# A change to a kernel

A Trainium2 kernel in raw Bass. Each change is traced through the code before it is run; then its result is given, and at the end why.

## The inputs

From the reference program:

~~~python
D_MODEL = 1024
BATCH = 1
SEQ = 512
DEPTH = 2
GRID_W = 64
CTX_LEN = 256
MIX_WIDTH = D_MODEL
F_GROUPS = 4
F_CH = MIX_WIDTH // 2 // F_GROUPS
F_WIDTH = F_GROUPS * F_CH
H_DIFF = 4
DH = MIX_WIDTH // 2 // H_DIFF // 2
DV = 2 * DH
QK_WIDTH = H_DIFF * 2 * DH
ATT_WIDTH = H_DIFF * DV
F0 = 0
Q0 = F0 + F_WIDTH
K0 = Q0 + QK_WIDTH
V0 = K0 + QK_WIDTH
G0 = V0 + ATT_WIDTH
EVEN_IN = G0 + MIX_WIDTH
CONV_WIDTH = MIX_WIDTH
CONV_K = 3
ODD_IN = 4 * CONV_WIDTH
N_EVEN = (DEPTH + 1) // 2
N_ODD = DEPTH // 2
ROPE_BASE = 10000.0
Q_BLOCK = 128
EPS = 1e-6
ATTN_SCALE = DH ** -0.5
HEAD_DIM = 64
A_HEADS = 8
A_KV = 2
B_HEADS = 8
B_KV = 2
C_HEADS = 16
D_FF = 2816
WINDOW = 128
NA_KH = 8
NA_KW = 16
ROPE_THETA = 10000.0
EVEN_IN_2 = (A_HEADS + 2 * A_KV + B_HEADS + 2 * B_KV) * HEAD_DIM
EVEN_OUT = (A_HEADS + B_HEADS) * HEAD_DIM
ODD_IN_2 = 3 * C_HEADS * HEAD_DIM
ODD_OUT = C_HEADS * HEAD_DIM
NEG_INF = -1e30
_drawn_inputs = setup_inputs
def setup_inputs(seed=0):
    out = dict(first_inputs(seed))
    for name, value in second_inputs(seed + 1).items():
        if name != "x":
            out[name + "_2"] = value
    return out
def setup_inputs(seed=0):
    import zlib
    import numpy as np
    out = dict(_drawn_inputs(seed))
    spreads = {}
    factors = {'even_q_norm': 8.0,
     'even_k_norm': 8.0,
     'even_lambda_q1': 8.0,
     'even_subln': 6.927,
     'mix_norm_2': 2.692,
     'a_q_norm_2': 8.0,
     'a_k_norm_2': 8.0,
     'b_sink_2': 64.0,
     'c_rel_bias_2': 7.107}
    for name, (base, spread) in spreads.items():
        noise = np.random.default_rng([zlib.crc32(name.encode()), seed]).standard_normal(out[name].shape)
        drawn = base * np.exp(spread * noise) if base else spread * noise
        out[name] = __import__('jax').numpy.asarray(drawn.astype(out[name].dtype))
    for name, factor in factors.items():
        out[name] = (out[name] * factor).astype(out[name].dtype)
    return out
~~~

## The kernel

This version passes the check below. Parts that the changes do not touch are left out, as marked.

~~~python
import math
from contextlib import ExitStack
import concourse.bass as bass
from concourse import mybir
import numpy as np
P = 128
F32 = mybir.dt.float32
F32R = mybir.dt.float32r
ALU = mybir.AluOpType
ACT = mybir.ActivationFunctionType
AX = mybir.AxisListType
D = 1024
# ... lines 13 to 21 left out
KT = D // P
# ... lines 23 to 64 left out
def calls_before(c, what):
    return sum(1 for x in CALLS[:c] if (x[2] is not None if what == "norm" else x[4]))
# ... lines 67 to 69 left out
def build(nc, wstream, vecs, lams, xt, ctxt, cmat, rope, dft, wmask, nmask, nbias, out):
    with ExitStack() as ctx:
# ... lines 72 to 89 left out
        pb = ctx.enter_context(nc.psum_tensor("pb", [P, 8, 512], F32))
        ident, ones, bones, rot_axial, rot_1d = (mat[:, i, :] for i in range(5))
        sq = [nb[:, 0, :], nb[:, 1, :]]
        acc, sd, rstd = nb[:, 2, :], nb[:, 3, :], nb[:, 4, :]
# ... lines 94 to 152 left out
        s_still = sem("still_zero")
        s_split = sem("w_split")
        s_group = sem("groups_multiplied")
        s_ada = sem("ada_groups_multiplied")
        s_ev = sem("banks_evacuated")
        s_ld = {n: sem("loaded_" + n) for n in ("vec", "mat", "x", "ctx", "rope", "dft", "dftc", "x2", "wmask", "lams",
                                                 "nmask")}
        s_nb = [sem(f"loaded_bias{b}") for b in range(2)]
        s_dve = sem("dve_chain")
        s_csil = sem("c_silu")
        s_par = sem("params_ready")
        s_dft_hi, s_dft_lo = sem("dft_hi"), sem("dft_lo")
        s_fu_hi = sem("fourier_u_hi")
        s_f1, s_f2 = sem("fourier_step1"), sem("fourier_step2")
        s_fab_hi, s_fab_lo = sem("fourier_ab_hi"), sem("fourier_ab_lo")
        s_fo = sem("fourier_out")
        s_qsq, s_qss, s_qrot = sem("qk_square"), sem("qk_sums"), sem("qk_rotated")
        s_qrs, s_qm, s_qhi, s_qlo = sem("qk_rstd"), sem("qk_done"), sem("qk_hi"), sem("qk_lo")
        s_qcx = sem("k_ctx_evacuated")
        s_qgain = sem("qk_gained")
        s_vhi, s_vlo, s_vt = sem("v_hi"), sem("v_lo"), sem("v_turned")
        s_row = sem("modulation_rows")
        s_turned = sem("modulation_turned")
        s_czero = sem("c_windows_zeroed")
        s_cwin = sem("c_window_written")
        s_fold = sem("fold_matrix_written")
        s_zero = sem("band_corners_zeroed")
        s_lam = sem("lambda_exp")
        s_accp, s_csum, s_rcol = sem("n6_sums_by_column"), sem("n6_column_sums"), sem("n6_column_roots")
        s_eps, s_qms, s_table = sem("n3_eps_row"), sem("qk_means"), sem("tables_scaled")
        at = {n: sem("attn_" + n) for n in ("s", "mx", "e", "r", "p0", "p", "t", "hi", "lo", "o", "ob", "osq", "oss",
                                            "oln", "ors", "y", "yhi", "ylo", "dg", "oad", "c")}
        bt = {n: sem("attn2_" + n) for n in ("s", "mx", "e", "sink", "r", "p", "t", "hi", "lo", "o", "yhi", "ylo")}
        ct = {n: sem("attn3_" + n) for n in ("s", "mx", "e", "p", "t", "hi", "lo", "o", "yhi", "ylo", "qk_hi", "bm", "r")}
        ht = {n: sem("conv_" + n) for n in ("s", "yhi", "ylo")}
        ft = {n: sem("ffn_" + n) for n in ("s", "a", "ahi", "alo")}
        NORMS = ["n0", "n0c", "n1", "n2", "n3", "n4", "n5", "n6x", "n6", "n7", "n8"]
        ns = {n: sem(f"norm_{n}") for n in ("sq", "acc", "ss", "ln", "rs", "t", "hi", "lo")}
        s_out = sem("stored")
        TILE0, tiles = {}, 0
        for name, n in [("gate_in", 8), ("fourier", 4), ("k", 4), ("q", 4), ("v", 4), ("even_out", 8),
                        ("odd_in", 32), ("odd_out", 8), ("ffn0", 52), ("even2", 12), ("even2_out", 8),
                        ("ffn1", 52), ("ffn2", 52), ("odd2_v", 8), ("odd2_qk", 16), ("odd2_out", 8),
                        ("ffn3", 52)]:
            TILE0[name] = tiles
            tiles += n
        FFN_X = {"ffn0": "n2", "ffn1": "n4", "ffn2": "n5", "ffn3": "n7"}
# ... lines 200 to 211 stand in the diff
        block = ctx.enter_context(nc.Block())
        def xtile(m):
            return x[:, m, :] if isinstance(m, int) else x[:, bass.ds(m, 1), :].rearrange("p o n -> p (o n)")
        def tile(a, m):
            return a[:, m, :] if isinstance(m, int) else a[:, bass.ds(m, 1), :].rearrange("p o n -> p (o n)")
        def by_column(ap):
            return ap.rearrange("p (r c) -> p c r", c=GRID_W)
        def col_order(ap):
            return ap.rearrange("p (c r) -> p c r", r=ROWS)
        @block.sync
        def _(sp):
            def free(seg, back, t=0):
                if seg.startswith("ada"):
                    base = 0 if seg == "ada0" else COUNT["ada0"]
                    sp.wait_ge(s_ada, t * RAW + (base + back + 1))
                else:
                    sp.wait_ge(s_split, t * RAW + (SPL0[seg] + back + 1))
            def load(g, j):
                src = wstream[g] if isinstance(g, int) else wstream[bass.ds(g, 1)].rearrange("o p c -> p (o c)")
                sp.dma_start(raw[:, j, :], src).then_inc(s_raw[j], 16)
            for n, (seg, groups) in enumerate(SEGMENTS):
                order = EVEN2 if seg == "even2" else range(groups)
                for j in range(RAW):
                    if n > 0:
                        before, many = SEGMENTS[n - 1]
                        free(before, many - RAW + j)
                    load(RAW0[seg] + order[j], j)
                if seg == "even2":
                    for i in range(RAW, groups):
                        free(seg, i - RAW)
                        load(RAW0[seg] + order[i], i % RAW)
                elif groups > RAW:
                    with sp.Fori(1, groups // RAW) as t:
                        for j in range(RAW):
                            free(seg, j - RAW, t)
                            load(t * RAW + (RAW0[seg] + j), j)
        @block.gpsimd
        def _(pool):
            pool.memset(still[:, :], 0.0).then_inc(s_still, 1)
            pool.wait_ge(s_still, 1)
            def split(g, n, t=0, guard=True):
                j = n % RAW
                pool.wait_ge(s_raw[j], t * 16 + 16 * (g // RAW + 1))
                if guard:
                    pool.wait_ge(s_group, t * RAW + (n - SPLIT + 1))
                pool.tensor_tensor(still[:, 0:1], still[:, 1:2], still[:, 2:3], ALU.add)
                pool.tensor_scalar(w_hi[:, n % SPLIT, :], raw[:, j, :], 1.0, 1.0, ALU.mult, ALU.mult)\
# ... lines 259 to 300 left out
            for seg, groups in SEGMENTS:
# ... lines 302 to 350 left out
                if seg == "odd2_qk":
# ... lines 352 to 354 left out
                    pool.wait_ge(ns["lo"], norm0("n6", "lo") + KT)
                    for w in range(32):
                        bias_mask(w)
                        i = 3 if w == 0 else (w + 7) // 2
                        if (w == 0 or w % 2 == 1) and i < groups:
                            split(g0 + i, n0 + i)
                        if w in (25, 27):
                            split(RAW0["odd2_out"] + (w - 25) // 2, SPL0["odd2_out"] + (w - 25) // 2)
                    continue
                if seg == "odd2_out":
                    for i in range(2, groups):
                        split(g0 + i, n0 + i)
                    continue
                for j in range(RAW):
                    split(g0 + j, n0 + j, guard=n0 + j >= SPLIT)
                if groups > RAW:
                    with pool.Fori(1, groups // RAW) as t:
                        for j in range(RAW):
                            split(g0 + j, n0 + j, t)
        @block.tensor
        def _(pe):
            def arrived(n, t=0):
                pe.wait_ge(s_split, t + (n + 1))
            def bank_free(tile_no, t=0):
                if not (isinstance(t, int) and tile_no + t < 4):
                    pe.wait_ge(s_ev, t + (tile_no - 3))
            def group(bank, n, rhs, ready=None, t=0, kn=KT, k0=0, first=True, last=True,
                      middle=None):
                arrived(n, t)
                for k in range(kn):
                    if middle and k == kn // 2:
                        middle()
                    if ready:
                        ready(k0 + k)
                    for i, (a, b) in enumerate(PASSES):
                        mm = pe.matmul(pb[:, bank, :], W[a][:, n % SPLIT, k * P:(k + 1) * P], rhs(b, k0 + k),
                                       start=(first and k == 0 and i == 0),
                                       stop=(last and k == kn - 1 and i == 2))
                mm.then_inc(s_group, 1)
            def two_groups(tile_no, n, rhs, ready):
                for i in range(2):
                    bank_free(tile_no + i)
                    arrived(n + i)
                steps = [(i, k) for k in range(KT // 2) for i in range(2)]
                steps += [(i, k) for i in range(2) for k in range(KT // 2, KT)]
                for i, k in steps:
                    ready(k)
                    for q, (a, b) in enumerate(PASSES):
                        mm = pe.matmul(pb[:, i, :], W[a][:, (n + i) % SPLIT, k * P:(k + 1) * P], rhs(b, k),
# ... lines 404 to 409 stand in the diff
            def h_ready(norm, part="lo"):
                return lambda k: pe.wait_ge(ns[part], norm0(norm, part) + k + 1)
            pe.wait_ge(s_csil, 1)
            for i in range(COUNT["ada0"]):
                if i == 8:
                    pe.wait_ge(s_ld["mat"], 16)
                    sum_squares("n0")
                if i == 12:
                    sum_squares("n0c", 6, CTX)
                pe.wait_ge(s_raw[i % RAW], 16 * (i // RAW + 1))
                q = i // 4
                for kk in range(2):
                    k = 2 * (i % 4) + kk
                    mm = pe.matmul(pb[0:8, 0, :], C_WIN[:, k, 6 - 2 * q:14 - 2 * q],
                                   raw[:, i % RAW, kk * TOK:(kk + 1) * TOK],
                                   start=(i == 0 and kk == 0), stop=(i == COUNT["ada0"] - 1 and kk == 1))
                mm.then_inc(s_ada, 1)
            def turn_rows(n, src, bank):
                for q in range(4):
                    mm = pe.transpose(pb[:, bank, n * q:n * q + n], src[0:n, q * P:(q + 1) * P], ident[0:n, 0:n])
                mm.then_inc(s_turned, 1)
            def ada_pair(u):
                for i in (2 * u, 2 * u + 1):
                    g = RAW0["ada1"] + i
                    pe.wait_ge(s_raw[g % RAW], 16 * (g // RAW + 1))
                    q = i // 4
                    for kk in range(2):
                        k, c = 2 * (i % 4) + kk, 2 * (i % 2) + kk
                        mm = pe.matmul(pb[32 * c:32 * c + 32, 0, :], c_win[:, k, 7 - q:39 - q],
                                       raw[:, g % RAW, kk * TOK:(kk + 1) * TOK], start=(i < 2),
                                       stop=(i >= COUNT["ada1"] - 2))
                    mm.then_inc(s_ada, 1)
            def fold_rows(src, bank):
                for q in range(4):
                    mm = pe.matmul(pb[:, bank, 8 * q:8 * q + 8], src[:, q * P:(q + 1) * P], fold, start=True, stop=True)
                mm.then_inc(s_turned, 1)
            pe.wait_ge(s_row, 1)
            turn_rows(8, tb[:, 2, :], 4)
            two_groups(TILE0["gate_in"], SPL0["gate_in"], lambda b, k: HA[b][:, k, 0:TOK], h_ready("n0"))
            for m in range(2, 8):
                bank_free(TILE0["gate_in"] + m)
                group(m % 4, SPL0["gate_in"] + m, lambda b, k: HA[b][:, k, 0:TOK])
            def fourier1(g):
                pe.wait_ge(s_ev, TILE0["fourier"] + g + 1)
                if g == 0:
                    pe.wait_ge(s_dft_lo, 3)
                for t in range(4):
                    if t % 2 == 0 and g > 0:
# ... lines 458 to 463 left out
            def fourier2(g):
# ... lines 465 to 467 left out
                else:
                    pe.wait_ge(ns["rs"], norm0("n0c", "rs") + 1)
# ... lines 470 to 484 left out
            def qk_extra(c):
                _, _, gain, _, roped, n = CALLS[c]
                if gain is not None:
                    pe.wait_ge(s_qsq, calls_before(c, "norm") + 1)
                    pe.matmul(pb[:, 6 if n == TOK else 5, 0:n], bones, sq[n != TOK][:, 0:n],
# ... lines 490 to 537 left out
            def scores_a(u):
# ... lines 539 to 542 left out
                for i, (a, b) in enumerate(PASSES):
                    for n0, n1, bank in ((0, TOK, 4), (TOK, KEYS, 5)):
                        for m in range(2):
                            rows = slice(64 * m, 64 * m + 64)
                            mm = pe.matmul(pb[:, bank + 2 * m, 0:n1 - n0], QA[a][rows, h, t * P:(t + 1) * P],
                                           KA[b][rows, h, n0:n1], start=(i == 0), stop=(i == 2))
# ... lines 549 to 573 left out
            def out_sums_a(h):
                pe.wait_ge(at["oad"], h + 1)
                pe.wait_ge(at["lo"], min(8 * h + 15, 32))
                pe.matmul(pb[:, 2, :], ones, nb[:, 1, :], start=True, stop=True).then_inc(at["oss"], 1)
            def even_out_part(m, k0, k1):
                if k0 == 0:
                    if m >= 4:
                        bank_free(TILE0["even_out"] + m)
                    arrived(SPL0["even_out"] + m)
                for k in range(k0, k1):
                    pe.wait_ge(at["ylo"], k + 1)
                    for i, (a, b) in enumerate(PASSES):
                        n = SPL0["even_out"] + m
                        mm = pe.matmul(pb[:, 4 + m % 4, :], W[a][:, n % SPLIT, k * P:(k + 1) * P], YA[b][:, k, :],
                                       start=(k == 0 and i == 0), stop=(k == KT - 1 and i == 2))
                if k1 == KT:
                    mm.then_inc(s_group, 1)
            pe.wait_ge(s_vlo, 2)
            pe.wait_ge(s_qlo, 12)
            for u in range(21):
                if u < 16:
                    scores_a(u)
                if u == 17:
                    pe.wait_ge(at["e"], 32)
                    even_out_part(0, 0, 4)
                if 2 <= u < 18:
                    if u - 1 in SUMS_AT:
                        pe.wait_ge(at["oln"], SUMS_AT.index(u - 1) + 1)
                    turn_a(u - 2)
                if u == 0:
                    pe.wait_ge(s_ev, TILE0["even_out"] - 3)
                    pe.wait_ge(s_cwin, 1)
                if u < len(ADA_PAIRS):
                    for i in range(ADA_PAIRS[u]):
                        ada_pair(sum(ADA_PAIRS[:u]) + i)
                if u == 18:
                    even_out_part(0, 4, 6)
                if 4 <= u < 20:
                    values_a((u - 4) // 2, u % 2)
                if u == 14:
                    pe.wait_ge(s_row, 2)
                    pe.wait_ge(s_fold, 1)
                    fold_rows(tb[:, 7, :], 0)
                if u in SUMS_AT:
                    if u == 20:
                        even_out_part(1, 0, 1)
                    out_sums_a(SUMS_AT.index(u))
            even_out_part(0, 6, 7)
            even_out_part(1, 1, 3)
            even_out_part(0, 7, KT)
# ... lines 624 to 630 stand in the diff
                group(j, SPL0["odd_in"] + j, lambda b, k: H[b][:, k, :])
            with pe.Fori(1, 8) as t:
                for j in range(4):
                    bank_free(TILE0["odd_in"] + j, t * 4)
                    group(j, SPL0["odd_in"] + j, lambda b, k: H[b][:, k, :], None, t * 4)
            for m in range(8):
                bank_free(TILE0["odd_out"] + m)
                group(m % 4, SPL0["odd_out"] + m, lambda b, k: YO[b][:, k, :],
                      (lambda k: pe.wait_ge(ht["ylo"], k + 1)) if m == 0 else None)
            def ffn(name):
                n0, t0, norm, i = SPL0[name], TILE0[name], FFN_X[name], FFN_NUM[name]
                for j in range(4):
                    bank_free(t0 + j)
                    group(j, n0 + j, lambda b, k: H[b][:, k, :], h_ready(norm) if j == 0 else None,
                          middle=(lambda: sum_squares(norm)) if j == 1 else None)
                with pe.Fori(1, JT // 2) as t:
                    for j in range(4):
                        bank_free(t0 + j, t * 4)
                        group(j, n0 + j, lambda b, k: H[b][:, k, :], None, t * 4)
                with pe.Fori(0, 2) as t:
                    for m in range(4):
                        bank_free(t0 + 44 + m, t * 4)
                        for c in range(3):
                            pe.wait_ge(ft["alo"], JT * i + min(8 * c + 8, JT))
# ... lines 655 to 661 stand in the diff
                def extras():
                    if m == 1:
                        sum_squares("n3", 5)
                    if 1 <= m <= 10:
                        qk_extra(12 + m - 1)
                group(m % 4, SPL0["even2"] + m, lambda b, k: H[b][:, k, :], h_ready("n3") if m == 0 else None,
                      middle=extras)
            for m in range(11):
                even2_tile(m)
            def turn_v(i):
                pe.wait_ge(s_ev, TILE0["even2"] + 11 + i)
                if i == 1:
                    pe.wait_ge(s_vlo, 4)
                for t in range(4):
                    mm = pe.transpose(pb[:, V_BANKS[i], t * P:(t + 1) * P], tb[:, 6 + i, t * P:(t + 1) * P], ident)
                mm.then_inc(s_vt, 1)
            def pair_b(w):
                return w // 16, (w % 16) // 4, w % 4
            def scores_b(w):
                g, i, j = pair_b(w)
                if 2 <= w < 18:
                    pe.wait_ge(bt["e"], 2 * (w - 2) + 2)
                elif w >= 18:
                    pe.wait_ge(bt["mx"], w - 1)
                lo, hi = (0, 4) if g == 0 else (chunks_of(j)[0], chunks_of(j)[-1] + 1)
                for q, (a, b) in enumerate(PASSES):
                    for side in range(2):
                        rows = slice(64 * side, 64 * side + 64)
                        mm = pe.matmul(pb[:, S_BANKS[w % 2][side], 0:(hi - lo) * P],
                                       E_Q[g][a][rows, i, j * P:(j + 1) * P], E_K[g][b][rows, lo * P:hi * P],
                                       start=(q == 0), stop=(q == 2))
                        if q == 2:
                            mm.then_inc(bt["s"], 1)
            def turn_b(w):
                g, i, j = pair_b(w)
                for side in range(2):
                    n = 2 * w + side
                    pe.wait_ge(bt["p"], n + 1)
                    if n >= 3:
                        pe.wait_ge(bt["lo"], n - 2)
                    cs = 4 if g == 0 else len(chunks_of(j))
                    off = 0 if g == 0 else SINK - cs * P
                    for c in range(cs):
                        mm = pe.transpose(pb[:, T_BANKS[n % 3], c * P:(c + 1) * P],
                                          tb[:, P_ROWS[w % 4][side], off + c * P:off + (c + 1) * P], ident)
                    mm.then_inc(bt["t"], 1)
            GLOBAL = [[(k, 2 * half, 2 * half + 2) for k in range(4)] for half in range(2)]
            BANDED = [[(1, 0, 2), (0, 0, 2), (2, 1, 2)], [(2, 2, 4), (3, 2, 4), (1, 2, 3)]]
# ... lines 710 to 763 left out
            for half in range(2):
                pe.wait_ge(s_ev, TILE0["odd2_v"])
                if half == 1:
                    pe.wait_ge(ns["rs"], norm0("n6", "rs") + 1)
                    pe.wait_ge(s_rcol, 2)
                for i in range(4):
                    n = SPL0["odd2_v"] + 4 * half + i
                    arrived(n)
                    for kk in range(2):
                        k = 2 * i + kk
                        if half == 0:
                            pe.wait_ge(ns["lo"], norm0("n6x", "lo") + k + 1)
                            if k == 3:
                                sum_squares("n6")
                                pe.wait_ge(s_accp, 1)
                                for t in range(4):
                                    mm = pe.matmul(pb[:, 6, t:t + 1], accp[:, t * P:(t + 1) * P], ones[:, 0:1],
# ... lines 781 to 825 left out
            def qk_piece(n):
                m, piece = divmod(n, 4)
                if piece == 0:
                    pe.wait_ge(s_ev, TILE0["odd2_qk"] + (m - 1 if m > 1 else -4))
                    arrived(SPL0["odd2_qk"] + m)
                    if m == 0:
                        pe.wait_ge(ns["lo"], norm0("n6", "lo") + KT)
# ... lines 833 to 874 left out
        def _(act):
# ... lines 876 to 879 left out
            def norm_square(norm, k, src, n=TOK):
                if k >= 2:
                    act.wait_ge(ns["acc"], norm0(norm, "acc") + k - 1)
                act.activation(sq[k % 2][:, 0:n], src, ACT.Square).then_inc(ns["sq"], 1)
            def norm_rstd(norm, bank=7, n=TOK, dst=rstd):
                act.wait_ge(ns["ss"], norm0(norm, "ss") + 1)
                if norm == "n0c":
                    act.wait_ge(ns["rs"], norm0(norm, "rs"))
                act.activation(sd[:, 0:n], pb[:, bank, 0:n], ACT.Ln, scale=1.0 / D, bias=eps_col)\
                    .then_inc(ns["ln"], 1)
                act.wait_ge(ns["ln"], norm0(norm, "ln") + 1)
                act.activation(dst[:, 0:n], sd[:, 0:n], ACT.Exp, scale=-0.5).then_inc(ns["rs"], 1)
            def norm_hi(norm, k, dst, t_in, shift=None):
                act.wait_ge(ns["t"], norm0(norm, "t") + k + 1)
# ... lines 894 to 910 left out
            act.wait_ge(ns["ss"], norm0("n0", "ss") + 1)
# ... lines 912 to 915 left out
            norm_rstd("n0")
            norm_rstd("n0c", 6, CTX, sq[0])
# ... lines 918 to 924 left out
            act.wait_ge(ns["lo"], norm0("n0c", "lo") + 8)
# ... lines 926 to 952 left out
            def qk_square(c, bank):
                n = CALLS[c][5]
                act.activation(sq[n != TOK][:, 0:n], pb[:, bank, 0:n], ACT.Square).then_inc(s_qsq, 1)
# ... lines 956 to 994 left out
                    h = (u - 8) // 4
                    act.wait_ge(at["o"], 2 * h + 2)
                    act.activation(nb[:, 1, :], pb[:, 1, :], ACT.Square).then_inc(at["osq"], 1)
                if u - 1 in SUMS_AT:
                    h = SUMS_AT.index(u - 1)
                    act.wait_ge(at["oss"], h + 1)
                    act.activation(nb[:, 2, :], pb[:, 2, :], ACT.Ln, scale=1.0 / P).then_inc(at["oln"], 1)
                    act.wait_ge(at["oln"], h + 1)
                    act.activation(nb[:, 3, :], nb[:, 2, :], ACT.Exp, scale=-0.5).then_inc(at["ors"], 1)
                if u - 2 in SUMS_AT:
                    h = SUMS_AT.index(u - 2)
                    act.wait_ge(at["y"], h + 1)
                    act.activation(YA[0][:, 4 + h, :], nb[:, 4, :], ACT.Copy).then_inc(at["yhi"], 1)
                if 2 <= u < 18:
                    if u % 2 == 0 and u >= 6:
                        act.wait_ge(at["o"], u // 2 - 2)
                    turned_hi(u - 2, 0)
                if u < 16:
                    if u >= 2:
                        act.wait_ge(at["t"], 2 * (u - 2) + 2)
                    for m in range(2):
                        act.wait_ge(at["mx"], 2 * u + m + 1)
                        act.activation(pbuf(u)[:, m * KEYS:(m + 1) * KEYS],
                                       pb[:, 4 + 2 * m:6 + 2 * m, :].rearrange("p a b -> p (a b)")[:, 0:KEYS],
                                       ACT.Exp, bias=tiny[:, 16 + 2 * (u % 2) + m:17 + 2 * (u % 2) + m],
                                       accum_out=sum0(u) if m == 0 else tiny[:, 20 + u % 2:21 + u % 2])\
                            .then_inc(at["e"], 1)
                if 2 <= u < 18:
                    turned_hi(u - 2, 1)
                if u == 0:
                    act.wait_ge(s_lam, 2)
                    act.activation(tiny[:, 4:6], tiny[:, 2:4], ACT.Exp).then_inc(s_lam, 1)
                if 1 <= u < 5:
                    act.activation(YA[0][:, u - 1, :], x[:, u - 1, :], ACT.Copy).then_inc(at["yhi"], 1)
            act.wait_ge(at["ylo"], 8)
            act.dma_start(x[:, :, :], xt).then_inc(s_ld["x2"], 16)
            def next_norm(norm, m, evacuated):
                act.wait_ge(s_ev, evacuated)
                if norm == "n6":
                    act.activation(col_order(H[0][:, m, :]), by_column(x[:, m, :]), ACT.Copy,
                                   scale=vcol("mix_g", 8 + m)).then_inc(ns["hi"], 1)
                if norm in LATER:
                    gain, i = LATER[norm]
                    scale = vec[:, VEC[gain] + i + m:VEC[gain] + i + m + 1] if isinstance(m, int) else \
                        vec[:, bass.ds(m + (VEC[gain] + i), 1)]
                    act.activation(tile(H[0], m), xtile(m), ACT.Copy, scale=scale).then_inc(ns["hi"], 1)
            def tail(norm, tile0):
                for m in range(8):
# ... lines 1043 to 1049 stand in the diff
                    dst, src = H[0][:, k, :], tb[:, k % 2, :]
                    if permute:
                        dst, src = col_order(O_H[0][:, k, :]), by_column(src)
                    if permute and k == 6:
                        v_rows_hi(0)
                    if shift is None:
                        act.activation(dst, src, ACT.Copy).then_inc(ns["hi"], 1)
                    else:
                        act.activation(dst, src, ACT.Identity, bias=par[:, shift + k:shift + k + 1])\
                            .then_inc(ns["hi"], 1)
            tail("n1", TILE0["even_out"])
            hi_tiles("n1", 56)
            with act.Fori(0, 8) as t:
                act.wait_ge(s_group, t * 4 + (SPL0["odd_in"] + 4))
                act.activation(tb[:, 3, :], pb[:, 3, :], ACT.Silu).then_inc(ht["s"], 1)
                act.wait_ge(s_ev, t * 4 + (TILE0["odd_in"] + 4))
                act.activation(tile(YO[0], t), tb[:, 6, :], ACT.Copy).then_inc(ht["yhi"], 1)
            act.preload_act_table_set(LN_EXP)
            tail("n2", TILE0["odd_out"])
            def ffn(name):
                t0, i, nxt = TILE0[name], FFN_NUM[name], FFN_NEXT[name]
                with act.Fori(0, JT // 2) as t:
                    for j in range(2):
                        act.wait_ge(s_ev, t * 4 + (t0 + 2 * j + 1))
                        act.activation(tb[:, 2 + j, :], tb[:, j, :], ACT.Silu).then_inc(ft["s"], 1)
                        act.wait_ge(ft["a"], t * 2 + (JT * i + j + 1))
                        act.activation(tile(A_FFN[0], t * 2 + j), tb[:, 6 + j, :], ACT.Copy)\
                            .then_inc(ft["ahi"], 1)
                act.preload_act_table_set(LN_EXP)
                tail(nxt, t0 + 44)
            ffn("ffn0")
            dest = {0: E_Q[0][0][:, 0, :], 1: E_Q[0][0][:, 1, :], 2: E_Q[0][0][:, 2, :], 3: E_Q[0][0][:, 3, :],
                    4: E_K[0][0], 5: E_K[1][0], 6: E_Q[1][0][:, 0, :], 7: E_Q[1][0][:, 1, :],
                    8: E_Q[1][0][:, 2, :], 9: E_Q[1][0][:, 3, :]}
            c = 12
            for m in range(10):
                act.wait_ge(s_group, SPL0["even2"] + m + 1)
                if CALLS[c][2] is not None:
                    qk_square(c, m % 4)
                qk_rest(c, dest[m])
                if m == 0:
                    act.wait_ge(s_eps, 1)
                    norm_rstd("n3", 5, dst=acc)
                c += 1
            wm = nb[:, 1, 0:3 * P]
            act.dma_start(wm, wmask).then_inc(s_ld["wmask"], 16)
            def v_hi(i):
                act.wait_ge(s_vt, i + 1)
# ... lines 1098 to 1210 left out
            for k in range(KT):
                act.wait_ge(ns["t"], norm0("n8", "t") + k + 1)
# ... lines 1213 to 1215 left out
        def _(dve):
# ... lines 1217 to 1221 left out
            def norm_add(norm, k, n=TOK):
                dve.wait_ge(ns["sq"], norm0(norm, "sq") + k + 1)
                if k == 0:
                    dve.tensor_copy(acc[:, 0:n], sq[0][:, 0:n]).then_inc(ns["acc"], 1)
                else:
                    dve.wait_ge(ns["acc"], norm0(norm, "acc") + k)
                    dve.tensor_tensor(acc[:, 0:n], acc[:, 0:n], sq[k % 2][:, 0:n], ALU.add)\
                        .then_inc(ns["acc"], 1)
# ... lines 1230 to 1233 left out
            for k in range(KT):
                norm_add("n0", k)
            dve.wait_ge(ns["ss"], norm0("n0", "ss") + 1)
            for k in range(KT):
                norm_add("n0c", k, CTX)
# ... lines 1239 to 1253 left out
            def norm_now(norm, k, src, rs, scale, t_buf):
                if k >= 2:
                    dve.wait_ge(ns["lo"], norm0(norm, "lo") + k - 1)
                dve.scalar_tensor_tensor(t_buf, src, scale, rs, ALU.mult, ALU.mult).then_inc(ns["t"], 1)
            def norm_lo(norm, k, dst_lo, dst_hi, t_buf, shift=None):
                dve.wait_ge(ns["hi"], norm0(norm, "hi") + k + 1)
                if shift is None:
                    dve.wait_ge(ns["t"], norm0(norm, "t") + k + 1)
                    dve.tensor_tensor(dst_lo, t_buf, dst_hi, ALU.subtract).then_inc(ns["lo"], 1)
                else:
                    dve.wait_ge(ns["t"], norm0(norm, "t") + k + 1)
                    dve.scalar_tensor_tensor(dst_lo, t_buf, shift, dst_hi, ALU.add, ALU.subtract)\
                        .then_inc(ns["lo"], 1)
            dve.wait_ge(ns["rs"], norm0("n0", "rs") + 1)
# ... lines 1268 to 1274 left out
            dve.wait_ge(ns["rs"], norm0("n0c", "rs") + 1)
            ctx_in = tb[:, 4:8, :].rearrange("p a (b n) -> p (a b) n", n=CTX)
            for k in range(KT + 1):
                if k < KT:
                    norm_now("n0c", k, ctx_in[:, k, :], sq[0][:, 0:CTX], par[:, 24 + k:25 + k],
# ... lines 1280 to 1309 left out
            def qk_gain(c, bank):
# ... lines 1311 to 1314 left out
                ins = dve.tensor_scalar(tb[:, 0 if n == TOK else 5, 0:n], pb[:, bank, 0:n], scale, None, ALU.mult)
# ... lines 1316 to 1321 left out
                dve.scalar_tensor_tensor(tb[:, 1, :], pb[:, bank, :], scale, rt[:, 0 if gain is not None else 2, :],
                                         ALU.mult, ALU.mult).then_inc(s_ev, 1)
            def qk_mean(c):
                if c == 12:
                    dve.wait_ge(ns["ss"], norm0("n3", "ss") + 1)
# ... lines 1327 to 1329 left out
                else:
                    dve.wait_ge(s_qrs, 2 * calls_before(c, "norm"))
                    dve.wait_ge(ns["rs"], norm0("n3", "rs") + 1)
# ... lines 1333 to 1424 left out
                    h = SUMS_AT.index(u - 2)
                    dve.wait_ge(at["yhi"], 4 + h + 1)
                    dve.tensor_tensor(YA[1][:, 4 + h, :], nb[:, 4, :], YA[0][:, 4 + h, :].bitcast(F32),
                                      ALU.subtract).then_inc(at["ylo"], 1)
                if head is not None and head < 3:
                    eps_added(head)
                if 2 <= u < 18:
                    turned_lo(u - 2, 1)
                if u < 16:
                    dve.wait_ge(at["e"], 2 * u + 2)
                    dve.reciprocal(tiny[:, 24 + u % 2:25 + u % 2], tiny[:, 20 + u % 2:21 + u % 2]).then_inc(at["r"], 1)
                if 2 <= u < 6:
                    dve.wait_ge(at["yhi"], u - 1)
                    dve.tensor_tensor(YA[1][:, u - 2, :], x[:, u - 2, :], YA[0][:, u - 2, :].bitcast(F32),
                                      ALU.subtract).then_inc(at["ylo"], 1)
                if u == 6:
                    dve.tensor_reduce(fold, ident.rearrange("p (c q) -> p q c", c=4)[:, 0:8, :], AX.X, ALU.add)\
                        .then_inc(s_fold, 1)
                if u == 16:
                    dve.wait_ge(s_turned, 2)
                    link(dve.tensor_tensor(by_chunk(par[:, 48:80]),
                                           pb[:, 0, 0:32].rearrange("p (q c) -> p c q", q=4),
                                           by_chunk(vec[:, ada_b + 16:ada_b + 48]), ALU.add))
                    dve.scalar_tensor_tensor(par[:, 64:72], par[:, 64:72], 1.0,
                                             vec[:, VEC["norm_g"] + 8:VEC["norm_g"] + 16], ALU.add, ALU.mult)\
                        .then_inc(s_par, 1)
                    dve.wait_ge(s_par, 2)
            def update(norm, m, bank, scale, permute=False):
                xm, src = xtile(m), pb[:, bank, :]
                if permute:
                    xm, src = by_column(xm), col_order(src)
                dve.scalar_tensor_tensor(xm, src, scale, xm, ALU.mult, ALU.add).then_inc(s_ev, 1)
            def tail(norm, seg, groups_per_tile, group0, tile0, scale, permute=False, bank0=0):
                for m in range(8):
                    dve.wait_ge(s_group, group0 + groups_per_tile * (m + 1))
                    if m == 0 and seg == "even_out":
                        dve.wait_ge(s_ld["x2"], 16)
                    update(norm, m, bank0 + m % 4, scale(m), permute)
                    if norm == "n6":
                        dve.wait_ge(ns["hi"], norm0("n6x", "hi") + m + 1)
                        dve.wait_ge(s_ev, tile0 + m + 1)
                        dve.scalar_tensor_tensor(col_order(H[1][:, m, :]), by_column(x[:, m, :]), vcol("mix_g", 8 + m),
                                                 col_order(H[0][:, m, :].bitcast(F32)), ALU.mult, ALU.subtract)\
                            .then_inc(ns["lo"], 1)
                    if norm in LATER:
                        gain, i = LATER[norm]
                        dve.wait_ge(ns["hi"], norm0(norm, "hi") + m + 1)
                        dve.wait_ge(s_ev, tile0 + m + 1)
# ... lines 1473 to 1479 stand in the diff
            def norm_tiles(norm, scale, shift=None, permute=False):
                dve.wait_ge(ns["rs"], norm0(norm, "rs") + 1)
                for k in range(KT + 1):
                    if k < KT:
                        norm_now(norm, k, x[:, k, :], rstd, scale(k), tb[:, k % 2, :])
                    if k >= 1:
                        q = k - 1
                        lo, hi, t_in = H[1][:, q, :], H[0][:, q, :].bitcast(F32), tb[:, q % 2, :]
                        if permute:
                            lo, hi, t_in = col_order(O_H[1][:, q, :]), col_order(O_H[0][:, q, :].bitcast(F32)), \
                                by_column(t_in)
                        if permute and q == 6:
                            v_rows_lo(0)
                        norm_lo(norm, q, lo, hi, t_in, None if shift is None else shift(q))
            tail("n1", "even_out", 1, SPL0["even_out"], TILE0["even_out"], lambda m: par[:, 48 + m:49 + m], bank0=4)
            norm_tiles("n1", lambda k: par[:, 64 + k:65 + k], lambda k: par[:, 56 + k:57 + k])
            padded = tb[:, 4:6, :].rearrange("p a b -> p (a b)")
            link(dve.memset(padded[:, 0:1], 0.0))
            link(dve.memset(padded[:, TOK + 1:TOK + 2], 0.0))
            chain0 = chain[0]
            LINKS = 3
            with dve.Fori(0, 8) as t:
                def taps(w):
                    return vec[:, bass.ds(t + (VEC["conv_w"] + 8 * w), 1)]
                def linked(n, ins):
                    ins.then_inc(s_dve, 1)
                    dve.wait_ge(s_dve, t * LINKS + (chain0 + n))
                n0, t0 = SPL0["odd_in"], TILE0["odd_in"]
                dve.wait_ge(s_group, t * 4 + (n0 + 1))
                dve.tensor_copy(tb[:, 0, :], pb[:, 0, :]).then_inc(s_ev, 1)
                dve.wait_ge(s_group, t * 4 + (n0 + 2))
                dve.wait_ge(s_ev, t * 4 + (t0 + 1))
                dve.tensor_tensor(padded[:, 1:TOK + 1], tb[:, 0, :], pb[:, 1, :], ALU.mult).then_inc(s_ev, 1)
                dve.wait_ge(s_ev, t * 4 + (t0 + 2))
                linked(1, dve.tensor_scalar(tb[:, 1, :], padded[:, 0:TOK], taps(0), None, ALU.mult))
                linked(2, dve.scalar_tensor_tensor(tb[:, 1, :], padded[:, 1:TOK + 1], taps(1), tb[:, 1, :],
                                                   ALU.mult, ALU.add))
                linked(3, dve.scalar_tensor_tensor(tb[:, 1, :], padded[:, 2:TOK + 2], taps(2), tb[:, 1, :],
                                                   ALU.mult, ALU.add))
                dve.wait_ge(s_group, t * 4 + (n0 + 3))
                dve.tensor_tensor(tb[:, 2, :], tb[:, 1, :], pb[:, 2, :], ALU.mult).then_inc(s_ev, 1)
                dve.wait_ge(ht["s"], t + 1)
                dve.wait_ge(s_ev, t * 4 + (t0 + 3))
                dve.tensor_tensor(tb[:, 6, :], tb[:, 2, :], tb[:, 3, :], ALU.mult).then_inc(s_ev, 1)
                dve.wait_ge(ht["yhi"], t + 1)
                dve.tensor_tensor(tile(YO[1], t), tb[:, 6, :], tile(YO[0], t).bitcast(F32), ALU.subtract)\
                    .then_inc(ht["ylo"], 1)
            chain[0] += 8 * LINKS
            tail("n2", "odd_out", 1, SPL0["odd_out"], TILE0["odd_out"], lambda m: par[:, 72 + m:73 + m])
            def ffn(name):
                n0, t0, i = SPL0[name], TILE0[name], FFN_NUM[name]
                dve.wait_ge(ns["rs"], norm0(FFN_X[name], "rs") + 1)
# ... lines 1532 to 1545 left out
                tail(FFN_NEXT[name], name, 3, n0 + 44, t0 + 44, lambda m: 0.5)
# ... lines 1547 to 1550 left out
            def v_copy(i):
                dve.wait_ge(s_group, SPL0["even2"] + 11 + i)
                dve.tensor_tensor(tb[:, 6 + i, :], pb[:, 2 + i, :], acc, ALU.mult).then_inc(s_ev, 1)
            c = 12
            for m in range(11):
# ... lines 1556 to 1564 left out
                if m in (1, 2):
                    dve.wait_ge(ns["rs"], norm0("n3", "rs") + 1)
                    dve.tensor_tensor(rt[:, 1 + m, :], rt[:, 1 + m, :], acc, ALU.mult).then_inc(s_table, 1)
# ... lines 1568 to 1686 left out
            dve.wait_ge(ns["rs"], norm0("n8", "rs") + 1)
# ... lines 1688 to 1690 left out
def constants():
    f = np.float32
    ident, ones = np.eye(P, dtype=f), np.ones((P, P), f)
    head = np.kron(np.eye(2, dtype=f), np.ones((DH, DH), f))
# ... lines 1695 to 1702 left out
    cmat = np.stack([ident, ones, head, rotation(16), rotation(32)], 1)
# ... lines 1704 to 1715 left out
    norm = 1.0 / math.sqrt(TOK * P)
# ... lines 1717 to 1805 left out
~~~

## The check

Each version is built for the chip and then run in the instruction-level simulator with its race detector on. The run must end, and the outputs must be finite and agree with the reference within bounds. A version can fail by a data race, a semaphore race, a deadlock, NaN or inf, wrong values, a read of memory that it has not written, or a refusal by the build. The simulator fills memory that was never written with NaN and refuses most reads of bytes that still belong to an earlier tile. The race detector takes semaphore waits and drains, with what follows from them, as order. Queue order serves between TensorE's matmuls and transposes, except in the row-tile case below; on another engine it does not order a compute instruction's write after an earlier compute instruction's read, whatever the distance. It also counts as data races, when nothing orders them, two engines on one PSUM bank and 32-partition quadrant, reads included; two matmuls from different row tiles of one tiling mode into one bank and quadrant; and two Pool instructions in which different Q7 cores both read or both write the same 16 partitions, the cores being counted from each operand's start partition. A wait on an engine's compute instruction covers its earlier compute instructions. Most reads of SBUF or PSUM bytes last written under another tensor's name are refused, padding included.

## Change 1, to the kernel above

~~~diff
--- before.py
+++ after.py
@@ -200,12 +200,15 @@
         FFN_NEXT = {"ffn0": "n3", "ffn1": "n5", "ffn2": "n6", "ffn3": "n8"}
         FFN_NUM = {"ffn0": 0, "ffn1": 1, "ffn2": 2, "ffn3": 3}
         LATER = {"n2": ("ffn1_g", 0), "n3": ("mix_g", 0), "n4": ("ffn2_g", 0), "n5": ("ffn1_g", 8), "n6x": ("mix_g", 8), "n7": ("ffn2_g", 8)}
+        LAST_SQUARE = ("n1", "n8")
         def norm0(norm, what):
             def of(k):
                 if k == "n6x":
                     return KT if what in ("hi", "lo") else 0
                 if what in ("ss", "ln", "rs"):
                     return 1
+                if what == "acc" and k in LAST_SQUARE:
+                    return KT - 1
                 return 0 if (what == "t" and k in LATER) else KT
             return sum(of(k) for k in NORMS[:NORMS.index(norm)])
         accp, rcol = nb[:, 0, :], tiny[:, 52:56]
@@ -404,6 +407,11 @@
                                        start=(k == 0 and q == 0), stop=(k == KT - 1 and q == 2))
                     if k == KT - 1:
                         mm.then_inc(s_group, 1)
+            def sum_squares_late(norm, bank=7):
+                pe.wait_ge(ns["acc"], norm0(norm, "acc") + KT - 1)
+                pe.matmul(pb[:, bank, :], ones, acc, start=True, stop=False)
+                pe.wait_ge(ns["sq"], norm0(norm, "sq") + KT)
+                pe.matmul(pb[:, bank, :], ones, sq[(KT - 1) % 2], start=False, stop=True).then_inc(ns["ss"], 1)
             def sum_squares(norm, bank=7, n=TOK):
                 pe.wait_ge(ns["acc"], norm0(norm, "acc") + KT)
                 pe.matmul(pb[:, bank, 0:n], ones, acc[:, 0:n], start=True, stop=True).then_inc(ns["ss"], 1)
@@ -624,7 +632,7 @@
             even_out_part(1, 3, KT)
             for m in range(2, 8):
                 even_out_part(m, 0, KT)
-            sum_squares("n1")
+            sum_squares_late("n1", 3)
             two_groups(TILE0["odd_in"], SPL0["odd_in"], lambda b, k: H[b][:, k, :], h_ready("n1"))
             for j in (2, 3):
                 bank_free(TILE0["odd_in"] + j)
@@ -655,7 +663,7 @@
                             group(m, n0 + 44 + 3 * m + c, lambda b, k: A_FFN[b][:, k, :], None, t * 12,
                                   kn=min(8, JT - 8 * c), k0=8 * c, first=(c == 0), last=(c == 2))
                 if FFN_NEXT[name] == "n8":
-                    sum_squares(FFN_NEXT[name])
+                    sum_squares_late(FFN_NEXT[name])
             ffn("ffn0")
             def even2_tile(m):
                 bank_free(TILE0["even2"] + m)
@@ -1043,7 +1051,7 @@
                     next_norm(norm, m, tile0 + m + 1)
                     norm_square(norm, m, x[:, m, :])
                 if norm != "n3":
-                    norm_rstd(norm)
+                    norm_rstd(norm, 3 if norm == "n1" else 7)
             def hi_tiles(norm, shift=None, permute=False):
                 for k in range(KT):
                     act.wait_ge(ns["t"], norm0(norm, "t") + k + 1)
@@ -1473,7 +1481,8 @@
                         dve.scalar_tensor_tensor(H[1][:, m, :], x[:, m, :], vcol(gain, i + m),
                                                  H[0][:, m, :].bitcast(F32), ALU.mult, ALU.subtract)\
                             .then_inc(ns["lo"], 1)
-                    norm_add(norm, m)
+                    if m < KT - 1 or norm not in LAST_SQUARE:
+                        norm_add(norm, m)
                 if norm == "n6":
                     dve.wait_ge(ns["acc"], norm0("n6", "acc") + KT)
                     dve.tensor_copy(col_order(accp), by_column(acc)).then_inc(s_accp, 1)
~~~

### Trace

1. The hunks in order:
- `LAST_SQUARE = ("n1", "n8")`; `norm0` now counts `KT - 1` = 7 on `ns["acc"]` for those two.
- New `sum_squares_late`: two matmuls into one bank, `acc` first, then `sq[1]` = `nb[:, 1, :]`; it waits on `ns["acc"]` and `ns["sq"]` and increments `ns["ss"]`.
- PE calls it for n1 with bank 3 instead of 7.
- PE calls it for n8 at the end of `ffn`, bank 7.
- ScalarE `tail` passes bank 3 to `norm_rstd` for n1.
- VectorE `tail` skips `norm_add` at m = 7 for n1 and n8.

2. Semaphore counts of `ns["acc"]`. Before n1 stand n0 and n0c, 8 each, so the n1 base is 16. VectorE adds for m = 0..6, taking the value to 23. `sum_squares_late` waits for 16 + 7 = 23. The n2 base becomes 16 + 7 = 23, and n2 still makes 8 increments, to 31, which `sum_squares` awaits. n8 is last in `NORMS`, so nothing follows its short count. n6x still adds 0. The final printed `ns["acc"]` wait, `norm0("n6", "acc") + KT`, concerns a norm that keeps all eight adds. The counts agree.

3. Can ScalarE's squares stall on the shorter count? `norm_square` waits for `norm0(norm, "acc") + k - 1` from k = 2. For n1: k = 2 waits 17, k = 4 waits 19, k = 7 waits 22. VectorE reaches 22 with its m = 5 add, the last earlier reader of `sq[1]`. So k = 7 starts, and overwrites `sq[1]` only after that read. `ns["sq"]` rises to 16 + 8 = 24, the value PE waits for.

4. Can PE's early wait deadlock? PE issues all even_out parts, m = 0..7, before `sum_squares_late("n1", 3)`. m = 6 evacuates once `s_group` reaches base + 7, already issued. m = 7 needs base + 8, also issued. ScalarE follows `s_ev`; VectorE never waits for the new matmul before producing m = 7. For n8 the call stands after the `Fori(0, 2)` loop, with every down-projection group issued. No cycle appears.

5. Does the first n1 matmul hit a bank in use? It may run after m = 6's add while VectorE still reads m = 7's tile. That tile is `bank0 + m % 4` = 4 + 3 = bank 7. The matmul goes to bank 3, so the two differ. With the old bank 7 there would have been a clash; the bank change answers that.

6. Is bank 3 quiet beforehand? Attention's use of it lies partly in left-out lines. Whatever the readers were, VectorE's acc value 23 follows all its attention work on that engine, and it follows ScalarE's n1 squares through `ns["sq"]`, which come after ScalarE's attention reads. The Check says that a wait on an engine's compute instruction covers its earlier compute instructions, so reads by both engines are ordered before the bank 3 write. Even_out groups use banks 4..7, so no PE group has an open sum in bank 3.

7. Is bank 3 overwritten before ScalarE's `Ln` reads it? After the sum PE runs `two_groups` into banks 0 and 1, whose `ready(k)` reaches `norm0("n1", "lo") + 8`. VectorE raises `ns["lo"]` only after `dve.wait_ge(ns["rs"], norm0("n1", "rs") + 1)`, and `rs` comes from the `Exp` that follows a wait on `Ln`. Only then does group j = 3 write bank 3. The read is finished by then. The later conv `Silu` reads bank 3 only after `s_group` for that tile, a separate use.

8. Does the two-matmul sum accumulate properly? `start=True, stop=False`, then `start=False, stop=True`, consecutive on PE, same bank, same 128 partitions and 512 columns. The Trainium skill's PSUM page states that the first-flag matmul clears the bank's written bits and overwrites, and a matmul without it adds where bits are set. So the bank holds the column sums of squares for m = 0..6 plus m = 7: mathematically the old total. Both operands are slices of `nb`, as `acc` was before, and `ones` is the same stationary matrix; 512 fp32 fills one bank. `sq[(KT - 1) % 2]` is `sq[1]`, the buffer k = 7 writes. `nb` was already written under that name.

9. Did the removed `norm_add` carry needed waits? At m = 7 it made VectorE wait for `ns["sq"]` + 8, ordering ScalarE's read of `x[:, 7, :]`, and its own update through `s_ev`. For n1 the next VectorE lines are `norm_tiles`, beginning with the wait on `rs`. ScalarE issues `Exp` after the m = 7 square and after `act.wait_ge(s_ev, ...)`, so both orders come back. For n8 line 1686 waits `norm0("n8", "rs") + 1` before the output work; the rest there is left out, but that wait precedes it.

10. Are `acc`, `sq[0]` and `sq[1]` rewritten before PE has read them? `norm_rstd("n1", 3)` waits for `ss`, on the second matmul, which covers the first; it writes `nb[:, 3, :]` and `nb[:, 4, :]`, other rows. The next square is n2's k = 0, after `s_ev` of odd_out, which follows `s_group` increments on PE far later. The n2 `tensor_copy` into `acc` sits behind `ns["sq"]` of n2 and thus behind the same. Both overwrites are ordered.

11. n8 in bank 7. `group(m % 4, ...)` in the down loop uses banks 0..3, so evacuation of m = 7 reads bank 3 while the sum writes 7: no clash. The previous bank 7 sum is n7's; ScalarE's `Ln` on it preceded `rs`, awaited by VectorE at the head of `ffn("ffn3")`, and PE's later bank waits on `s_ev` follow from it. ScalarE's `tail` reads bank 7 for n8, matching. VectorE's printed reads here touch banks 0..3.

12. Weighing. No fault was found in counts, banks or buffers. The riskiest new access is the n1 sum in bank 3, whose later overwrite by odd_in tile 3 is held by `h_ready("n1")` through `rs`; its earlier users are held by the wait for acc 23. Left-out lines hold a little doubt about the attention banks. The forecast is a pass.

Verdict before the run: it passes the check (chance of passing: 92 in 100).

### Result

The version passed the check. It also gave the right result on a Trainium2 chip.

## Why change 1 passed

A near version failed with a data race:

~~~text
PsumBankConflict: PSUM bank conflict (core 0): DVE READ(pb) and the earlier PE WRITE(pb) both use PSUM bank 7, partitions 0-31, and nothing orders them: the earlier instruction is PE instruction #1619 and engine DVE is only synchronized with PE instructions through #1618.
Prior Instruction I-3975 :  PE Matmult wait:S[norm_acc]>=23 out=[dt.float32@pb_set+3584:[[4096, 128], [1, 512]]] in=[dt.float32@nb_set+1024:[[2560, 128], [1, 512]], dt.float32@mat_set+128:[[640, 128], [1, 128]]] start_tensor_calc=True stop_tensor_calc=False tile_size=(128, 128) tile_position=(0, 0) 
[cut]
~~~

From that version to this one:

~~~diff
--- before.py
+++ after.py
@@ -633,5 +633,5 @@
             for m in range(2, 8):
                 even_out_part(m, 0, KT)
-            sum_squares_late("n1")
+            sum_squares_late("n1", 3)
             two_groups(TILE0["odd_in"], SPL0["odd_in"], lambda b, k: H[b][:, k, :], h_ready("n1"))
             for j in (2, 3):
@@ -1052,5 +1052,5 @@
                     norm_square(norm, m, x[:, m, :])
                 if norm != "n3":
-                    norm_rstd(norm)
+                    norm_rstd(norm, 3 if norm == "n1" else 7)
             def hi_tiles(norm, shift=None, permute=False):
                 for k in range(KT):
~~~

The easiest place to break is the early first matmul in `sum_squares_late`. It waits only for `ns["acc"]` at 16 + 7 = 23, so VectorE may still be evacuating the last even_out tile. With `bank0=4`, that m = 7 tile lies in bank 4 + 3 = 7, and `update` reads it there.

The near version used the default `bank=7`. Its message names a PE matmul waiting on `norm_acc` >= 23, reading `nb` at 1024 (row 2, `acc`) and writing `pb` at 3584 = 7 × 512, against a VectorE read of bank 7. The VectorE instruction is cut; the m = 7 `update` is likely. VectorE is ordered after PE only through #1618, and the sum is #1619.

The old `sum_squares` waited for the eighth add, which VectorE issues after that read; this covered it. Now `sum_squares_late("n1", 3)` moves the sum away, and `norm_rstd(norm, 3 if norm == "n1" else 7)` reads it there. Odd_in tile 3 overwrites bank 3 only after `h_ready("n1")`, hence after `rs`.

n8 may stay in bank 7: its down-projection tiles use banks 0 to 3. The deciding rule, one bank and quadrant for one engine at a time, is in the check and the message; the Trainium skill's PSUM page says the same of the chip.

The trace in hindsight. The forecast was right. Step 5 decided it: m = 7 evacuates from bank 7 while the early matmul may run, so the early matmul needs another bank, here bank 3; the near run shows that conflict.

Step 9 is false at "line 1686 waits": the printed wait on n8's `rs` follows the lines left out up to 1686, so it is line 1687. Step 11 is false at "`group(m % 4, ...)` in the down loop": that loop calls `group(m, n0 + 44 + 3 * m + c, ...)` with m in `range(4)`; the banks 0..3 it draws are right.

Step 6 rested partly on left-out attention lines, and step 9 on left-out output lines. The pass settles both for the simulator, and the chip gave the right result.

To carry over. When a matmul is moved ahead of the last evacuation by shortening its semaphore wait, check which PSUM bank that evacuation still reads, and whether the dropped wait was what kept the two apart.
